# A change to a kernel

A Trainium2 kernel in raw Bass. Each change is traced through the code before it is run; then its result is given, and at the end why.

## The inputs

From the reference program:

~~~python
D_MODEL = 1024
BATCH = 1
SEQ = 256
DEPTH = 1
HEAD_DIM = 64
N_DIFF_HEADS = D_MODEL // 256
DIFF_WIDTH = N_DIFF_HEADS * 2 * HEAD_DIM
N_NAT_HEADS = D_MODEL // 128
NAT_WIDTH = N_NAT_HEADS * HEAD_DIM
MIX_WIDTH = DIFF_WIDTH + NAT_WIDTH
GRID_W = 64
NAT_KH_MAX = 8
NAT_KW = 16
Q_BLOCK = 128
N_EXPERTS = 32
TOP_K = 4
D_FF_EXPERT = D_MODEL
SWIGLU_LIMIT = 7.0
SWIGLU_ALPHA = 1.702
MOE_BLOCK = 128
RMS_EPS = 1e-6
DEPTH_2 = 2
N_ATT_HEADS = 8
ATT_WIDTH = N_ATT_HEADS * HEAD_DIM
N_CONV_GROUPS = 8
CONV_WIDTH = 512
MIX_WIDTH_2 = ATT_WIDTH + CONV_WIDTH
IN_COLS = 4 * ATT_WIDTH + 4 * CONV_WIDTH
CONV_K = 3
DILATED_CONFIGS = ((128, 1), (512, 4), (2048, 16))
NUM_BUCKETS = 32
MAX_DISTANCE = 1024
EPS = 1e-6
NEG = -1e30
FORCE_SCORE = 1e4
SB_HEADS = 8
SB_W = SB_HEADS * HEAD_DIM
NSA_HEADS = 8
NSA_GROUPS = 2
NSA_HPG = NSA_HEADS // NSA_GROUPS
NSA_W = NSA_HEADS * HEAD_DIM
NSA_KV_W = NSA_GROUPS * HEAD_DIM
CMP_LEN = 32
CMP_STRIDE = 16
SEL_BLOCK = 64
SEL_TOPN = 4
def setup_inputs(seed=0):
    out = dict(first_inputs(seed))
    for name, value in second_inputs(seed + 1).items():
        if name != "x":
            out[name + "_2"] = value
    for name, value in third_inputs(seed + 2).items():
        if name != "x":
            out[name + "_3"] = value
    return out
def setup_inputs(seed=0):
    import zlib
    import numpy as np
    out = dict(_drawn_inputs(seed))
    spreads = {}
    factors = {'g_pre_mix': 3.369,
     'g_post_mix': 2.96,
     'lam_k1': 4.096,
     'lam_q2': 4.107,
     'g_subln': 2.759,
     'nat_rpb': 4.662,
     'g_post_ffn': 7.256,
     'b_router': 3.089,
     'b1': 8.0,
     'b2': 8.0,
     'post_norm_g_2': 2.689,
     'norm_mix_3': 8.0,
     'norm_ffn_3': 64.0,
     'nsa_cmp_pe_3': 40.928,
     'hgrn_norm_3': 23.129,
     'norm_final_3': 7.753}
    for name, (base, spread) in spreads.items():
        noise = np.random.default_rng([zlib.crc32(name.encode()), seed]).standard_normal(out[name].shape)
        drawn = base * np.exp(spread * noise) if base else spread * noise
        out[name] = jnp.asarray(drawn.astype(out[name].dtype))
    for name, factor in factors.items():
        out[name] = (out[name] * factor).astype(out[name].dtype)
    return out
~~~

## The kernel

This version passes the check below. Parts that the changes do not touch are left out, as marked.

~~~python
from contextlib import ExitStack
import numpy as np
import concourse.bass as bass
from concourse import mybir
F32 = mybir.dt.float32
U32 = mybir.dt.uint32
ALU = mybir.AluOpType
ACT = mybir.ActivationFunctionType
AX = mybir.AxisListType.X
ADD, SUB, MUL, MAX, MIN = ALU.add, ALU.subtract, ALU.mult, ALU.max, ALU.min
D = 1024
EPS = 1e-6
NEG = -1e30
NE = 32
CAP = 64
class Queue:
    def __init__(self, sem, chained):
        self.sem, self.n, self.prog, self.seen, self.chained, self.vals = sem, 0, [], {}, chained, {}
    def last(self):
        return (self.sem, self.n)
    def wait(self, *toks):
        for sem, val in toks:
            if val > self.seen.get(sem.name, 0):
                self.seen[sem.name] = val
                self.prog.append(lambda e, s=sem, v=val: e.wait_ge(s, v))
    def op(self, fn, *toks, sig=True, chain=None):
        if self.chained if chain is None else chain:
            self.wait(self.last())
        self.wait(*toks)
        if not sig:
            self.prog.append(fn)
            return None
        self.n += 1
        self.prog.append(lambda e, f=fn: f(e).then_inc(self.sem, 1))
        return (self.sem, self.n)
    def load_value(self, key, ap, *toks):
        self.wait(*toks)
# ... lines 38 to 57 left out
class Loads:
    def __init__(self, q, sems):
        self.q, self.sems, self.n = q, sems, 0
    def start(self, out, in_, *toks):
        sem = self.sems[self.n % len(self.sems)]
        val = 16 * (self.n // len(self.sems))
        self.n += 1
        self.q.wait(*toks, (sem, val))
        self.q.prog.append(lambda e: e.dma_start(out, in_).then_inc(sem, 16))
        return (sem, val + 16)
class Ring:
    def __init__(self, bufs):
        self.bufs, self.idle = list(bufs), [(j, ()) for j in range(len(bufs))]
    def take(self):
        assert self.idle, "every buffer is in use"
        j, readers = self.idle.pop(0)
        return j, self.bufs[j], readers
    def free(self, j, *toks):
        self.idle.append((j, toks))
    def add(self, buf, *toks):
        self.bufs.append(buf)
        self.idle.insert(0, (len(self.bufs) - 1, toks))
    def drop(self, n):
        keep = len(self.bufs) - n
        assert len(self.idle) == len(self.bufs)
        self.gone = [t for j, toks in self.idle if j >= keep for t in toks]
        self.idle = [x for x in self.idle if x[0] < keep]
        self.bufs = self.bufs[:keep]
# ... lines 86 to 97 left out
def finish(steps):
    for _ in steps:
        pass
def constants():
# ... lines 102 to 105 left out
    parts = {}
# ... lines 107 to 109 left out
    cs = np.clip(c - 8, 0, 48)
    inside = (c[None, :] >= cs[:, None]) & (c[None, :] < cs[:, None] + 16)
    parts["nat"] = np.tile(np.where(inside, 0.0, NEG), (2, 4))
# ... lines 113 to 127 left out
    parts["slots"] = np.tile(np.arange(64.0), (128, 2))
    parts["iota16"] = np.tile(np.arange(16.0), (128, 1))
    parts["iota128"] = np.tile(np.arange(128.0), (128, 1))
# ... lines 131 to 134 left out
    return np.ascontiguousarray(np.concatenate(list(parts.values()), axis=1).astype(np.float32)), at
def bucket_index():
    rel = np.arange(-255, 256)
# ... lines 138 to 209 left out
def program(nc, ins, con_at, out):
    ctx = ExitStack()
    with ctx:
# ... lines 213 to 216 left out
        T = Queue(sem("s_pe"), False)
        V = Queue(sem("s_dve"), True)
        A = Queue(sem("s_act"), True)
        G = Queue(sem("s_pool"), True)
        S = Queue(sem("s_sp"), False)
        ld = Loads(S, [sem(f"s_ld{i}") for i in range(16)])
        X_ = sb("X", 2048)
        H_ = sb("H", 2048)
        HT_ = sb("HT", 2048)
# ... lines 226 to 229 left out
        ar = sb("ar", AR)
        X = X_[:, :].rearrange("p (q d) -> p q d", q=2)
        H = H_[:, :].rearrange("p (q d) -> p q d", q=2)
        HT = HT_[:, :].rearrange("p (k t) -> p k t", k=8)
        banks = Ring([ctx.enter_context(nc.psum_tensor(f"ps{i}", [128, 512], F32)) for i in range(8)])
        wr = Ring([wbuf[:, i * 4096:(i + 1) * 4096] for i in range(4)])
# ... lines 236 to 241 left out
        def col(n=1):
            used[0] += n
            assert used[0] <= 1024
            return sc[:, used[0] - n:used[0]]
        def arena(start, sizes):
            out_, o = [], start
            for n in sizes:
                out_.append(ar[:, o:o + n])
                o += n
            assert o <= AR, o
            return out_
        def fence():
            toks = [q.last() for q in (T, V, A, G)]
            for q in (T, V, A, G):
                q.wait(*toks)
            return toks
        def tt(q, o, a, b, op, *w):
            return q.op(lambda e: e.tensor_tensor(o, a, b, op), *w)
        def ts(q, o, a, s1, s2, op0, op1, *w):
            if op1 is None:
                return q.op(lambda e: e.tensor_scalar(o, a, s1, None, op0), *w)
            return q.op(lambda e: e.tensor_scalar(o, a, s1, s2, op0, op1), *w)
        def stt(o, a, s, b, op0, op1, *w):
            return V.op(lambda e: e.scalar_tensor_tensor(out=o, in0=a, scalar=s, in1=b, op0=op0, op1=op1), *w)
        def act(o, a, f, *w, scale=1.0, bias=0.0, accum=None):
            if accum is not None:
                return A.op(lambda e: e.activation(o, a, f, bias=bias, scale=scale, accum_out=accum), *w)
            return A.op(lambda e: e.activation(o, a, f, bias=bias, scale=scale), *w)
        def copy(q, o, a, *w):
            if q is A:
                return A.op(lambda e: e.activation(o, a, ACT.Copy), *w)
            return q.op(lambda e: e.tensor_copy(o, a), *w)
        def recip(o, a, *w):
            return V.op(lambda e: e.reciprocal(o, a), *w)
        def reduce(o, a, op, *w):
            return V.op(lambda e: e.tensor_reduce(o, a, AX, op), *w)
        def fill(q, o, v, *w):
            return q.op(lambda e: e.memset(o, v), *w)
        def mm(o, l, r, *w, start=True, stop=True, sig=False):
            return T.op(lambda e: e.matmul(o, l, r, start=start, stop=stop), *w, sig=sig)
        def tr(o, a, *w, sig=False):
            n = a.shape[0]
            return T.op(lambda e: e.transpose(o, a, ident[0:n, 0:n]), *w, sig=sig)
        def load_w(src, n=4096):
            j, buf, rel = wr.take()
            return j, buf[:, 0:n], ld.start(buf[:, 0:n], src, *rel)
        def row(name, a=0, b=None):
            r = ins[name][0:1, a:b if b is not None else ins[name].shape[1]]
            return bass.AP(r.tensor, r.offset, [[0, 128], [1, r.shape[1]]])
        def rows_steps(chunks, lhs, sink, *w, width=512, nk=8):
            for c, src in enumerate(chunks):
                j, buf, tok = load_w(src, nk * width)
# ... lines 294 to 303 left out
        def cols_steps(src, rhs, sink, *w):
            j, buf, tok = load_w(src)
# ... lines 306 to 327 left out
        def transposed(src, dst, *w, nk=8):
            for q in range(2):
                for k0 in range(0, nk, 4):
                    b, ps, rel = banks.take()
                    for k in range(k0, k0 + 4):
                        t = tr(ps[:, (k - k0) * 128:(k - k0 + 1) * 128], src[:, q, k * 128:k * 128 + 128], *rel, *w,
                               sig=(k == k0 + 3))
                    banks.free(b, copy(A, dst[:, k0:k0 + 4, q * 128:q * 128 + 128],
                                       ps[:, :].rearrange("p (k t) -> p k t", k=4), t))
            return A.last()
        def rstd_of(src, tmp, *w):
            s, m, r, o = col(2), col(2), col(2), col(2)
            for q in range(2):
                act(tmp, src[:, q, :], ACT.Square, *w, accum=s[:, q:q + 1])
            t = ts(V, m, s, 1.0 / D, EPS, MUL, ADD, A.last())
            t = act(r, m, ACT.Sqrt, t)
            recip(o, r, t)
            return o
        def normed(r, gain, shift, *w):
            for q in range(2):
                t = stt(H[:, q, :], X[:, q, :], r[:, q:q + 1], gain, MUL, MUL, *w)
                if shift is not None:
                    t = tt(V, H[:, q, :], H[:, q, :], shift, ADD)
            return transposed(H, HT, t)
        def add_normed(tmp, gain, *w):
            r = rstd_of(H, tmp, *w)
            for q in range(2):
                stt(H[:, q, :], H[:, q, :], r[:, q:q + 1], gain, MUL, MUL)
                tt(V, X[:, q, :], X[:, q, :], H[:, q, :], ADD)
            return V.last()
        def to_H(c, q, ps, t):
            return copy(A, H[:, q, c * 512:c * 512 + 512], ps[:, :], t)
        def sigmoid_of(o, a, *w):
            return act(o, a, ACT.Sigmoid, *w)
        t_con = ld.start(con[:, :], ins["con"])
        t_x = ld.start(X_[:, :], ins["x"])
        cc, cs = col(16), col(16)
        t_c = ld.start(cc, ins["ccol"])
        for q in (T, V, A, G):
# ... lines 367 to 375 stand in the diff
                b, ps, rel = banks.take()
                for k in range(8):
                    tp = mm(ps[:, :], CB[:, k, :], wv[:, k, :], tok, t, *rel, start=(k == 0), stop=(k == 7), sig=(k == 7))
                wr.free(j, tp)
                o = MOD[:, c * 512:c * 512 + 512]
                banks.free(b, tt(V, o, o, ps[:, :], ADD, tp, tb))
                yield
        def softmax(s, n, r, *w, gate=None):
            m, z = col(2), col(2)
            reduce(m, s, MAX, *w)
            t = ts(V, m, m, -0.125, None, MUL, None)
            yield
            for q in range(2):
                t2 = act(s[:, q, :], s[:, q, :], ACT.Exp, t, scale=0.125, bias=m[:, q:q + 1], accum=z[:, q:q + 1])
            yield
            recip(r, z, t2)
        def turned(s, pt_ring, t, n=256):
            b, ps, rel = banks.take()
            for kt in range(2):
                for q in range(2):
                    tp = tr(ps[:, kt * 256 + q * 128:kt * 256 + q * 128 + 128], s[:, q, kt * 128:kt * 128 + 128],
                            t, *rel, sig=(kt == 1 and q == 1))
            j, pt, prel = pt_ring.take()
            tc = copy(A, pt, ps[:, :], tp, *prel)
            banks.free(b, tc)
            return j, pt, tc, tp
        def scores(qT, kT, head, *w, khead=None):
            kh = head if khead is None else khead
            o = 64 * (head % 2)
            b, ps, rel = banks.take()
            for q in range(2):
                t = mm(ps[:, q * 256:q * 256 + 256], qT[o:o + 64, (head // 2) * 256 + q * 128:(head // 2) * 256 + q * 128 + 128],
                       kT[o:o + 64, (kh // 2) * 256:(kh // 2) * 256 + 256], *rel, *w, sig=(q == 1))
            return b, ps[:, :].rearrange("p (q k) -> p q k", q=2), t
        def attention_one():
            MOD, dq, dk, nq, nk, dv, nv, MIXf, O, SS, PP, CBf, GA = arena(0, [6144] + [1024] * 6 + [2048, 1024, 5 * 512, 3 * 512,
# ... lines 412 to 418 stand in the diff
            MIX = MIXf.rearrange("p (k t) -> p k t", k=8)
            r = rstd_of(X, H[:, 0, :])
            t = normed(r, sc1, sh1, V.last(), A.last())
            cols_of(ins["win"][0], HT, cols_to(dq), t)
            cols_of(ins["win"][1], HT, cols_to(dk))
            def rows_to(dst, n=512):
                return lambda c, q, ps, t: copy(A, dst[:, q * n:q * n + n], ps[:, 0:n], t)
            rows_of([ins["win"][2]], HT, rows_to(dv))
            def more_projections():
                yield from cols_steps(ins["win"][3], HT, cols_to(nq))
# ... lines 429 to 435 stand in the diff
            lv, gs = O[:, 0:256], H[:, 0, 0:128]
            t_l = ld.start(lv, row("lam"), *[q.last() for q in (T, V, A, G)])
            t_gs = ld.start(gs, row("gsub"))
            ls, lam = col(2), col(1)
            lp = H[:, 0, 128:256].rearrange("p (m d) -> p m d", m=2)
            lw = lv.rearrange("p (m c d) -> p m c d", m=2, c=2)
            tt(V, lp, lw[:, :, 0, :], lw[:, :, 1, :], MUL, t_l)
            t = reduce(ls, lp, ADD)
            t = act(ls, ls, ACT.Exp, t)
            tt(V, lam, ls[:, 0:1], ls[:, 1:2], SUB, t)
            ts(V, lam, lam, 0.2, None, ADD, None)
            ts(V, gs, gs, 0.8, None, MUL, None, t_gs)
            S2 = Ring([SS[:, i * 512:i * 512 + 512] for i in range(5)])
            P2 = Ring([PP[:, i * 512:i * 512 + 512] for i in range(3)])
            O4 = O.rearrange("p (q h e) -> p q h e", q=2, h=4)
            def diff(h):
                maps = []
                for m in range(2):
# ... lines 454 to 458 left out
                    maps.append((j, s, col(2)))
                    yield
                for j, s, r in maps:
                    yield from softmax(s, 256, r)
                s0, s1, r0, r1 = maps[0][1], maps[1][1], maps[0][2], maps[1][2]
                for q in range(2):
                    ts(V, s1[:, q, :], s1[:, q, :], r1[:, q:q + 1], lam, MUL, MUL)
# ... lines 466 to 523 left out
        def route(MOD):
            sh2, sc2 = MOD[:, 3 * D:4 * D], MOD[:, 4 * D:5 * D]
            WR, BR, GT, LG, RP, EX = arena(6144, [256, 32, 64, 64, 64, 64])
            t_w = ld.start(WR, ins["wr"], *[q.last() for q in (T, V, A, G)])
# ... lines 528 to 532 left out
            for q in range(2):
                for k in range(8):
                    t2 = mm(ps[:, q * 32:q * 32 + 32], HT[:, k, q * 128:q * 128 + 128], wv[:, k, :], t, t_w, *rel,
# ... lines 536 to 541 left out
            top, nm, z = col(16), col(2), col(2)
            ti, tf = col(16).bitcast(U32), col(16)
# ... lines 544 to 562 left out
        def experts(MOD, gates, chosen):
            gt2 = MOD[:, 5 * D:6 * D]
            ALLQ = (T, V, A, G)
# ... lines 566 to 571 left out
            now = [q.last() for q in ALLQ]
# ... lines 573 to 609 left out
            for q in ALLQ:
                q.wait(*more[0][2], *more[1][2], t_b1, t_pl)
# ... lines 612 to 634 left out
            def up(e, x, bg, bl, tm_r, xe_r, eb):
                jx, xe, tx = x
                bufs = []
                for gl, bk in ((0, bg), (1, bl)):
# ... lines 639 to 649 left out
                    if gl == 0:
# ... lines 651 to 654 left out
                        t_s = act(s, g, ACT.Sigmoid, tg, scale=1.702)
# ... lines 656 to 660 left out
            def turn(a, bk, at_r, tm_r):
# ... lines 662 to 666 left out
                ja, at, rel = at_r.take()
# ... lines 668 to 670 left out
            def down(e, a, bk, y_r, at_r):
                ja, at, ta = a
# ... lines 673 to 730 left out
            for e in range(NE + 1):
                if e < NE:
                    for q in ALLQ:
                        q.load_value(e, cnt[0:1, e:e + 1])
                    W[e] = [load_w(ins["w1"][4 * e + c]) for c in range(2)]
                    W[e] += [load_w(ins["w1"][4 * e + c]) for c in range(2, 4)]
# ... lines 737 to 739 left out
                    ebs.free(je, T.last())
                    for j, _, _ in W[e]:
                        wr.free(j, T.last())
# ... lines 743 to 745 left out
                    W[e] += [load_w(ins["w2"][2 * e + c]) for c in range(2)]
# ... lines 747 to 749 left out
                    break
                if prev is not None:
                    scatter(prev[0], 0, prev[1], (banks, banks), sgs, sts, ys)
                second_half_more(e)
                for j, _, _ in W[e][4:]:
                    wr.free(j, T.last())
                prev = (e, y)
# ... lines 757 to 780 stand in the diff
            cols_of(w[1], HT, cols_to(k_))
            rows_of([w[2]], HT, lambda c, q, ps, t: copy(A, v_[:, q * 512:q * 512 + 512], ps[:, :], t))
            t_qkv = A.last()
            jn, BNb, t_nb = load_w(ins["relb"])
            BN = BNb.rearrange("p (h q k) -> p h q k", h=8, q=2)
            S2 = Ring([SS[:, i * 512:i * 512 + 512] for i in range(4)])
            P2 = Ring([PP[:, i * 512:i * 512 + 512] for i in range(3)])
            cw = CW.rearrange("p (l k m) -> p l k m", l=2, k=3)
            uz = u.rearrange("p (m t) -> p m t", m=4)
            def gates_and_convolution():
                yield from cols_steps(w[4], HT, cols_to(u))
                yield from cols_steps(w[6], HT, cols_to(cg))
                t_z = tt(G, u, u, cg, MUL, A.last())
                yield from cols_steps(w[5], HT, cols_to(bg))
                yield from cols_steps(w[7], HT, cols_to(gc))
                cv = H[:, 1, :].rearrange("p (m t) -> p m t", m=4)
                for m in range(4):
                    w0, w1, w2 = (cw[:, n, k, m:m + 1] for k in range(3))
                    ts(V, cv[:, m, :], uz[:, m, :], w1, None, MUL, None, t_z, t_cw)
                    stt(cv[:, m, 1:256], uz[:, m, 0:255], w0, cv[:, m, 1:256], MUL, ADD)
                    stt(cv[:, m, 0:255], uz[:, m, 1:256], w2, cv[:, m, 0:255], MUL, ADD)
                t_cv = V.last()
                yield from cols_steps(w[3], HT, cols_to(ga))
                sg, sa = cg, H[:, 0, :]
                t_sg = act(sg, gc, ACT.Sigmoid, t_z)
                t_sa = act(sa, ga, ACT.Sigmoid)
                tt(G, gc, gc, sg, MUL, t_sg)
# ... lines 808 to 813 stand in the diff
                s = s.rearrange("p (q k) -> p q k", q=2)
                banks.free(b, stt(s, BN[:, h, :, :], 8.0, ps, MUL, ADD, t, t_nb, *rel))
                tt(V, s, s, C("dil").rearrange("p (q k) -> p q k", q=2), ADD)
                yield
                r = col(2)
                yield from softmax(s, 256, r)
                for q in range(2):
                    t = ts(V, s[:, q, :], s[:, q, :], r[:, q:q + 1], None, MUL, None)
# ... lines 822 to 826 left out
                for kt in range(2):
                    t = mm(ps[:, 0:256], v_[:, kt * 512 + (h // 2) * 128:kt * 512 + (h // 2) * 128 + 128],
                           pt[:, kt * 256:kt * 256 + 256], tc, *rel, start=(kt == 0), stop=(kt == 1), sig=(kt == 1))
                P2.free(jp, t)
                o = 64 * (h % 2)
                banks.free(b, copy(V, MIX[o:o + 64, h // 2, :], ps[o:o + 64, 0:256], t))
            interleave([dilated(h) for h in range(8)], 3, gates_and_convolution())
# ... lines 834 to 847 stand in the diff
            P2 = Ring([PP[:, i * 512:i * 512 + 512] for i in range(4)])
            def region(off, sizes):
                o, res = off, []
                for n in sizes:
                    res.append(R[:, o:o + n])
                    o += n
                assert o <= 9 * 1024
                return res
            def rows_to(dst, n=512, lo=0, hi=512):
                return lambda c, q, ps, t: copy(A, dst[:, q * n:q * n + n], ps[:, lo:hi], t)
            sq, sk, sv, ON, SX, nq, kv, vr = region(0, [1024, 1024, 1024, 256, 3 * 1024, 1024, 1024, 560])
            def next_projections():
                yield from cols_steps(W[3], HT, cols_to(nq))
                yield from cols_steps(W[4], HT, cols_to(kv))
                yield from rows_steps([ins["kvr3"]], HT, rows_to(vr, 280, 0, 280), width=280)
            cols_of(W[0], HT, cols_to(sq), t_h)
            cols_of(W[1], HT, cols_to(sk))
            rows_of([W[2]], HT, rows_to(sv))
            t_sb = A.last()
            fill(V, ON, 1.0)
            SB = Ring([SX[:, i * 1024:i * 1024 + 1024] for i in range(3)])
            before = C("before").rearrange("p (q k) -> p q k", q=2)
            def stick(h):
# ... lines 871 to 875 left out
                banks.free(b, ts(V, s, ps, 0.125, None, MUL, None, t, *rel, *xrel))
                t = stt(L, s, -1.0, s, MUL, MIN)
                yield
                act(L, L, ACT.Exp, t)
                yield
                t = act(L, L, ACT.Ln, bias=1.0)
# ... lines 882 to 911 left out
            now = [q.last() for q in (T, V, A, G)]
# ... lines 913 to 930 left out
            for g in range(2):
                o = 64 * g
                T.wait(T.last())
                for j in range(32):
                    t2 = mm(ps[0:64, g * 16:g * 16 + 15], wc[o:o + 64, 0, j, :], xp[o:o + 64, 0, :, j], t, t_wc, *rel,
# ... lines 936 to 940 left out
            for g in range(2):
                o = 64 * g
                T.wait(T.last())
                for j in range(32):
                    t2 = mm(ps[0:15, g * 64:g * 64 + 64], xp[o:o + 64, 1, :, j], wc[o:o + 64, 1, j, :], t, *rel,
# ... lines 946 to 952 left out
            def nsa(g, p):
# ... lines 954 to 960 left out
                jc, c, crel = cz.take()
# ... lines 962 to 1010 left out
            A.wait(t_kc)
# ... lines 1012 to 1015 left out
            now = [q.last() for q in (T, V, A, G)]
# ... lines 1017 to 1042 left out
            for h in range(4):
                q_, k_, f_ = (a[:, h * 256:h * 256 + 256] for a in (qh, kh, fh))
                fill(V, SF, 1.0, T.last())
                for grp in range(2):
                    j, buf, rel = hb.take()
# ... lines 1048 to 1063 left out
                    for s in range(2):
# ... lines 1065 to 1068 left out
                        pv = ps[:, :].rearrange("p (l t) -> p l t", l=4)
# ... lines 1070 to 1084 left out
                iv = [ih[:, s * 512 + h * 128:s * 512 + h * 128 + 128] for s in range(2)]
                mm(ps[:, 0:128], at[:, 0, 0:128], iv[0], t, t_i, *rel)
                mm(ps[:, 128:256], at[:, 0, 128:256], iv[0], start=True, stop=False)
                t = mm(ps[:, 128:256], at[:, 1, 0:128], iv[1], start=False, stop=True, sig=True)
                ov = OH.rearrange("p (q h e) -> p q h e", q=2, h=4)
                banks.free(b, copy(V, ov[:, :, h, :], ps[:, 0:256].rearrange("p (q e) -> p q e", q=2), t))
            finish(merge_gates)
            sqv, so = KQ[:, 0:1024].rearrange("p (g e) -> p g e", g=8), col(8)
            Og = OH.rearrange("p (g e) -> p g e", g=8)
            t_hn = ld.start(SS[:, 0:512], row("gains3", 3 * D, 3 * D + 512), T.last(), V.last())
            tt(V, sqv, Og, Og, MUL, T.last())
            reduce(so, sqv, ADD)
            t = ts(V, so, so, 1.0 / 128, EPS, MUL, ADD)
            t = act(so, so, ACT.Sqrt, t)
            recip(so, so, t)
# ... lines 1100 to 1110 left out
            fence()
            for n in range(3):
                def merge(c, q, ps, t, n=n):
                    o, g = H[:, q, c * 512:c * 512 + 512], gm[:, q, n, c * 512:c * 512 + 512]
                    if n == 0:
                        return tt(V, o, ps[:, :], g, MUL, t)
                    t = tt(V, g, ps[:, :], g, MUL, t)
                    tt(V, o, o, g, ADD)
                    return t
                rows_of([ins["wbr3"][2 * n + c] for c in range(2)], OT[:, n, :, :], merge, t_ot, V.last(), nk=4)
            transposed(H, HT, V.last())
            def residual(c, q, ps, t):
                o = X[:, q, c * 512:c * 512 + 512]
                return tt(V, o, o, ps[:, :], ADD, t)
# ... lines 1125 to 1136 stand in the diff
            QT = QTf.rearrange("p (m t) -> p m t", m=8)
# ... lines 1138 to 1270 stand in the diff
        S.wait(t_o)
        @block.sync
        def _(e):
            S.run(e)
        @block.gpsimd
        def _(e):
            G.run(e)
        @block.scalar
        def _(e):
            A.run(e)
        @block.tensor
        def _(e):
            T.run(e)
        @block.vector
        def _(e):
            V.run(e)
def kernel(**inputs):
    import concourse.bacc as bacc
    from concourse.bass_utils import run_bass_kernel_spmd
# ... lines 1290 to 1292 left out
    ins = {k: nc.dram_tensor(k + "_in", v.shape, F32, kind="ExternalInput").ap() for k, v in arrays.items()}
    out = nc.dram_tensor("out", (128, 2 * D), F32, kind="ExternalOutput").ap()
    program(nc, ins, con_at, out)
    r = run_bass_kernel_spmd(nc, [{k + "_in": v for k, v in arrays.items()}], core_ids=[0])
    return r.results[0]["out"].reshape(128, 2, D).transpose(1, 0, 2).reshape(1, 256, D)
~~~

## The check

Each version is built for the chip and then run in the instruction-level simulator with its race detector on. The run must end, and the outputs must be finite and agree with the reference within bounds. A version can fail by a data race, a semaphore race, a deadlock, NaN or inf, wrong values, a read of memory that it has not written, or a refusal by the build. The simulator fills memory that was never written with NaN and refuses most reads of bytes that still belong to an earlier tile.

## Change 1, to the kernel above

~~~diff
--- before.py
+++ after.py
@@ -367,9 +367,10 @@
             q.wait(t_con, t_x)
         t = act(cs, cc, ACT.Sigmoid, t_c)
         t_cs = tt(V, cs, cs, cc, MUL, t)
-        def modulation(chunks, MOD, CB, c0, bias, *w):
+        def spread_condition(CB, c0, *w):
+            return copy(G, CB, cs[:, c0:c0 + 8].rearrange("p (k o) -> p k o", o=1).to_broadcast([128, 8, 128]), t_cs, *w)
+        def modulation(chunks, MOD, CB, t, bias, *w):
             tb = ld.start(MOD, bias, *w)
-            t = copy(V, CB, cs[:, c0:c0 + 8].rearrange("p (k o) -> p k o", o=1).to_broadcast([128, 8, 128]), t_cs, *w)
             for c, src in enumerate(chunks):
                 j, buf, tok = load_w(src)
                 wv = buf.rearrange("p (k n) -> p k n", k=8)
@@ -412,7 +413,8 @@
                                                                                    1024, 4096])
             CB = CBf.rearrange("p (k n) -> p k n", k=8)
             t_g = ld.start(GA, row("gains"))
-            finish(modulation([ins["ada"][c] for c in range(6)], MOD[:, 0:3072], CB, 0, row("b_ada", 0, 3072)))
+            t_cb = spread_condition(CB, 0)
+            finish(modulation([ins["ada"][c] for c in range(6)], MOD[:, 0:3072], CB, t_cb, row("b_ada", 0, 3072)))
             sh1, sc1, gt1, sh2, sc2, gt2 = (MOD[:, i * D:i * D + D] for i in range(6))
             stt(sc1, sc1, 1.0, GA[:, 0:D], ADD, MUL, t_g)
             tt(V, gt1, gt1, GA[:, D:2 * D], MUL)
@@ -429,7 +431,7 @@
                 yield from cols_steps(ins["win"][4], HT, cols_to(nk))
                 yield from rows_steps([ins["win"][5]], HT, rows_to(nv))
             def more_modulation():
-                yield from modulation([ins["ada"][c] for c in range(6, 12)], MOD[:, 3072:6144], CB, 0, row("b_ada", 3072, 6144))
+                yield from modulation([ins["ada"][c] for c in range(6, 12)], MOD[:, 3072:6144], CB, t_cb, row("b_ada", 3072, 6144))
                 stt(sc2, sc2, 1.0, GA[:, 2 * D:3 * D], ADD, MUL)
                 tt(V, gt2, gt2, GA[:, 3 * D:4 * D], MUL)
             t_qkv = A.last()
@@ -757,24 +759,30 @@
             for i in range(2):
                 banks.free(more[i][0], V.last(), A.last(), T.last())
             wr.drop(2)
-            fence()
+            toks = fence()
             copy(V, H_[:, :], ACf)
             add_normed(TMf[:, 0:1024], gt2, V.last())
-            fence()
-        def layer_two(n):
-            MOD, GA, CBf = arena(0, [3072, 2048, 1024])
+            return toks
+        def modulation_two(n, toks):
+            MOD, = arena(20072 - 3072 if n else 0, [3072])
+            GA, CBf = arena(20072, [2048, 1024])
+            t_g = ld.start(GA, row("gains2", 2048 * n, 2048 * n + 2048), *toks)
             CB = CBf.rearrange("p (k n) -> p k n", k=8)
-            now = [q.last() for q in (T, V, A, G)]
-            t_g = ld.start(GA, row("gains2", 2048 * n, 2048 * n + 2048), *now)
-            finish(modulation([ins["ada2"][6 * n + c] for c in range(6)], MOD, CB, 8, row("b_ada2", 3072 * n, 3072 * n + 3072), *now))
-            sh, scl, gt = (MOD[:, i * D:i * D + D] for i in range(3))
+            t_cb = spread_condition(CB, 8, *toks)
+            yield from modulation([ins["ada2"][6 * n + c] for c in range(6)], MOD, CB, t_cb,
+                                  row("b_ada2", 3072 * n, 3072 * n + 3072), *toks)
+            scl, gt = MOD[:, D:2 * D], MOD[:, 2 * D:3 * D]
             stt(scl, scl, 1.0, GA[:, 0:D], ADD, MUL, t_g)
             tt(V, gt, gt, GA[:, D:2 * D], MUL)
-            fence()
+        def layer_two(n, toks):
+            MOD, = arena(20072 - 3072 if n else 0, [3072])
+            sh, scl, gt = (MOD[:, i * D:i * D + D] for i in range(3))
+            r = rstd_of(X, H[:, 0, :], V.last())
+            if n == 0:
+                finish(modulation_two(0, toks))
             q_, k_, v_, ga, u, bg, cg, gc, MIXf, SS, PP, CW = arena(3072, [1024] * 8 + [2048, 4 * 512, 3 * 512, 24])
             MIX = MIXf.rearrange("p (k t) -> p k t", k=8)
-            t_cw = ld.start(CW, ins["conv"], V.last(), G.last())
-            r = rstd_of(X, H[:, 0, :])
+            t_cw = ld.start(CW, ins["conv"], V.last(), G.last(), *toks)
             t = normed(r, scl, sh, A.last())
             w = [ins["win2"][8 * n + c] for c in range(8)]
             cols_of(w[0], HT, cols_to(q_), t)
@@ -808,6 +816,8 @@
                 tt(G, gc, gc, bg, MUL)
                 tt(G, MIX[:, 4:8, :], cv, gc.rearrange("p (m t) -> p m t", m=4), MUL, t_cv)
                 tt(G, ga, ga, sa, MUL, t_sa)
+                if n == 0:
+                    yield from modulation_two(1, [q.last() for q in (T, V, A, G)])
             def dilated(h):
                 b, ps, t = scores(q_, k_, h, t_qkv)
                 j, s, rel = S2.take()
@@ -834,14 +844,14 @@
             wr.free(jn, V.last())
             tt(V, MIX[:, 0:4, :], MIX[:, 0:4, :], ga.rearrange("p (m t) -> p m t", m=4), MUL, G.last())
             rows_of([ins["wout2"][2 * n + c] for c in range(2)], MIX, to_H, V.last(), G.last())
+            toks = fence()
             add_normed(SS[:, 0:1024], gt, A.last())
-            fence()
-        def mixer_three():
+            return toks
+        def mixer_three(toks):
             OTf, GM, G3, SS, PP, R = arena(0, [3 * 1024, 6144, 1024, 4 * 512, 4 * 512, 9 * 1024])
             OT = OTf.rearrange("p (b m t) -> p b m t", b=3, m=4)
-            now = [q.last() for q in (T, V, A, G)]
-            t_g = ld.start(G3, row("gains3", 0, D), *now)
-            r = rstd_of(X, H[:, 0, :])
+            r = rstd_of(X, H[:, 0, :], V.last())
+            t_g = ld.start(G3, row("gains3", 0, D), *toks)
             t_h = normed(r, G3, None, t_g, A.last())
             W = [ins["win3"][c] for c in range(15)]
             S2 = Ring([SS[:, i * 512:i * 512 + 512] for i in range(4)])
@@ -1125,12 +1135,12 @@
             rows_of([ins["wout3"][c] for c in range(2)], HT, residual, A.last())
             fence()
         def peer():
-            NJ = 64
-            GTf, SK, G3, QTf, KE, TI = arena(0, [NJ * 256, 2048, 1024, 2048, 128, 3 * 256])
-            RT, = arena(16384 + 2048 + 1024 + 2048 + 128 + 768, [2176])
+            NJ = 32
+            BUFf, SK, QTf, W1, W2, KE, TI = arena(0, [2 * NJ * 256, 2048, 2048, 1800, 256, 128, 3 * 256])
+            G3 = QTf[:, 0:1024]
             now = [q.last() for q in (T, V, A, G)]
             t_g = ld.start(G3, row("gains3", D, 2 * D), *now)
-            t_k = ld.start(KE, ins["keys"])
+            t_k = ld.start(KE, ins["keys"], *now)
             r = rstd_of(X, H[:, 0, :])
             normed(r, G3, None, t_g, A.last())
             fence()
@@ -1138,133 +1148,169 @@
             for c in range(2):
                 cols_of(ins["wq3"][c], HT, cols_to(QTf[:, c * 1024:c * 1024 + 1024]), A.last())
             t_q = A.last()
-            Hf = H_[:, :]
-            W1, W2, W3 = GTf[:, 0:2048], GTf[:, 2048:4096], GTf[:, 4096:6144]
+            W3 = H_[:, :]
             TI3 = TI.rearrange("p (n t) -> p n t", n=3)
             iota16 = C("iota16")
-            for q in range(2):
-                sv = SK.rearrange("p (h a k) -> p h a k", h=8, a=2)
-                for a in range(2):
-                    for h0 in (0, 4):
+            accs = [banks.take() for _ in range(4)]
+            first_rel = [r for a in accs for r in a[2]]
+            buf = [BUFf[:, i * NJ * 256:(i + 1) * NJ * 256] for i in range(2)]
+            read = [[], []]
+            filled = {}
+            def best_keys():
+                for q in range(2):
+                    sv = SK.rearrange("p (h a k) -> p h a k", h=8, a=2)
+                    for a in range(2):
+                        for h0 in (0, 4):
+                            b, ps, rel = banks.take()
+                            for hh in range(4):
+                                t = mm(ps[:, hh * 128:hh * 128 + 128], QT[64 * a:64 * a + 64, h0 + hh, q * 128:q * 128 + 128],
+                                       KE[64 * a:64 * a + 64, :], t_q, t_k, *rel, sig=(hh == 3))
+                            banks.free(b, copy(A, sv[:, h0:h0 + 4, a, :], ps[:, :].rearrange("p (h k) -> p h k", h=4), t, V.last()))
+                    t_s = A.last()
+                    top = W1[:, 0:256].rearrange("p (h a k) -> p h a k", h=8, a=2)
+                    ti = W1[:, 256:512].bitcast(U32).rearrange("p (h a k) -> p h a k", h=8, a=2)
+                    tf = W1[:, 512:768].rearrange("p (h a k) -> p h a k", h=8, a=2)
+                    cand = W2.rearrange("p (i j) -> p i j", i=16)
+                    best = W1[:, 768:896].rearrange("p (h k) -> p h k", h=8)
+                    pos = W1[:, 896:1024].bitcast(U32).rearrange("p (h k) -> p h k", h=8)
+                    ph = W1[:, 1024:1152]
+                    pl = W1[:, 1152:1280]
+                    def top16(vals, idx, src):
+                        V.op(lambda e: e.max(vals[:, 0:8], src), t_s)
+                        V.op(lambda e: e.max_index(idx[:, 0:8], vals[:, 0:8], src))
+                        V.op(lambda e: e.match_replace(src, vals[:, 0:8], src, -3e38))
+                        V.op(lambda e: e.max(vals[:, 8:16], src))
+                        V.op(lambda e: e.max_index(idx[:, 8:16], vals[:, 8:16], src))
+                    for h in range(8):
+                        for a in range(2):
+                            top16(top[:, h, a, :], ti[:, h, a, :], sv[:, h, a, :])
+                        if h % 2:
+                            yield
+                    copy(V, tf, ti)
+                    for h in range(8):
+                        t0 = top[:, h, 0, :].rearrange("p (k o) -> p k o", o=1).to_broadcast([128, 16, 16])
+                        t1 = top[:, h, 1, :].rearrange("p (o k) -> p o k", o=1).to_broadcast([128, 16, 16])
+                        tt(V, cand, t0, t1, ADD)
+                        top16(best[:, h, :], pos[:, h, :], W2)
+                        if h % 2:
+                            yield
+                    U = W1[:, 896:1024].bitcast(U32)
+                    pu = W1[:, 1280:1408].bitcast(U32)
+                    ts(V, pu, U, 4, None, ALU.logical_shift_right, None)
+                    copy(V, ph, pu)
+                    ts(V, pu, U, 15, None, ALU.bitwise_and, None)
+                    copy(V, pl, pu)
+                    res = W1[:, 1408:1792].rearrange("p (n s) -> p n s", n=3)
+                    for n, px in enumerate((ph, pl)):
+                        pv = px.rearrange("p (s o) -> p s o", o=1).to_broadcast([128, 128, 16])
+                        iv = iota16.rearrange("p (o r) -> p o r", o=1).to_broadcast([128, 128, 16])
+                        eq = W3.rearrange("p (s r) -> p s r", r=16)
+                        tt(V, eq, pv, iv, ALU.is_equal)
+                        for h in range(8):
+                            tv = tf[:, h, n, :].rearrange("p (o r) -> p o r", o=1).to_broadcast([128, 16, 16])
+                            eh = eq[:, h * 16:h * 16 + 16, :]
+                            tt(V, eh, eh, tv, MUL)
+                        reduce(res[:, n, :], eq, ADD)
+                        yield
+                    gt, gz, gm_ = res[:, 2, :].rearrange("p (h k) -> p h k", h=8), col(8), W1[:, 1792:1800]
+                    ts(V, gm_, best[:, :, 0:1].rearrange("p h k -> p (h k)"), -1.0, None, MUL, None)
+                    for h in range(8):
+                        t = act(gt[:, h, :], best[:, h, :], ACT.Exp, V.last(), bias=gm_[:, h:h + 1], accum=gz[:, h:h + 1])
+                    recip(gz, gz, t)
+                    tt(V, gt, gt, gz.rearrange("p (h o) -> p h o", o=1).to_broadcast([128, 8, 16]), MUL)
+                    b, ps, rel = banks.take()
+                    for n in range(3):
+                        t = tr(ps[:, n * 128:n * 128 + 128], res[:, n, :], V.last(), *rel, sig=(n == 2))
+                    t = copy(V, TI3[:, :, q * 128:q * 128 + 128], ps[:, 0:384].rearrange("p (n t) -> p n t", n=3), t)
+                    banks.free(b, t)
+            def hidden(part):
+                o = buf[part % 2].rearrange("p (j t) -> p j t", j=NJ)
+                for jc in range(part * NJ // 4, (part + 1) * NJ // 4):
+                    ju, wu, tu = load_w(ins["u"][jc])
+                    uv = wu.rearrange("p (j k i) -> p j k i", j=4, k=8)
+                    for jj in range(0, 4, 2):
                         b, ps, rel = banks.take()
-                        for hh in range(4):
-                            t = mm(ps[:, hh * 128:hh * 128 + 128], QT[64 * a:64 * a + 64, h0 + hh, q * 128:q * 128 + 128],
-                                   KE[64 * a:64 * a + 64, :], t_q, t_k, *rel, sig=(hh == 3))
-                        banks.free(b, copy(A, sv[:, h0:h0 + 4, a, :], ps[:, :].rearrange("p (h k) -> p h k", h=4), t, V.last()))
-                t_s = A.last()
-                top = W1[:, 0:256].rearrange("p (h a k) -> p h a k", h=8, a=2)
-                ti = W1[:, 256:512].bitcast(U32).rearrange("p (h a k) -> p h a k", h=8, a=2)
-                tf = W1[:, 512:768].rearrange("p (h a k) -> p h a k", h=8, a=2)
-                cand = W2.rearrange("p (h i j) -> p h i j", h=8, i=16)
-                best = W1[:, 768:896].rearrange("p (h k) -> p h k", h=8)
-                pos = W1[:, 896:1024].bitcast(U32).rearrange("p (h k) -> p h k", h=8)
-                ph = W1[:, 1024:1152]
-                pl = W1[:, 1152:1280]
-                def top16(vals, idx, src):
-                    V.op(lambda e: e.max(vals[:, 0:8], src), t_s)
-                    V.op(lambda e: e.max_index(idx[:, 0:8], vals[:, 0:8], src))
-                    V.op(lambda e: e.match_replace(src, vals[:, 0:8], src, -3e38))
-                    V.op(lambda e: e.max(vals[:, 8:16], src))
-                    V.op(lambda e: e.max_index(idx[:, 8:16], vals[:, 8:16], src))
-                for h in range(8):
-                    for a in range(2):
-                        top16(top[:, h, a, :], ti[:, h, a, :], sv[:, h, a, :])
-                copy(V, tf, ti)
-                for h in range(8):
-                    t0 = top[:, h, 0, :].rearrange("p (k o) -> p k o", o=1).to_broadcast([128, 16, 16])
-                    t1 = top[:, h, 1, :].rearrange("p (o k) -> p o k", o=1).to_broadcast([128, 16, 16])
-                    tt(V, cand[:, h, :, :], t0, t1, ADD)
-                    top16(best[:, h, :], pos[:, h, :], W2[:, h * 256:h * 256 + 256])
-                U = W1[:, 896:1024].bitcast(U32)
-                pu = W1[:, 1280:1408].bitcast(U32)
-                ts(V, pu, U, 4, None, ALU.logical_shift_right, None)
-                copy(V, ph, pu)
-                ts(V, pu, U, 15, None, ALU.bitwise_and, None)
-                copy(V, pl, pu)
-                res = W1[:, 1408:1792].rearrange("p (n s) -> p n s", n=3)
-                for n, px in enumerate((ph, pl)):
-                    pv = px.rearrange("p (s o) -> p s o", o=1).to_broadcast([128, 128, 16])
-                    iv = iota16.rearrange("p (o r) -> p o r", o=1).to_broadcast([128, 128, 16])
-                    eq = W3.rearrange("p (s r) -> p s r", r=16)
-                    tt(V, eq, pv, iv, ALU.is_equal)
-                    for h in range(8):
-                        tv = tf[:, h, n, :].rearrange("p (o r) -> p o r", o=1).to_broadcast([128, 16, 16])
-                        eh = eq[:, h * 16:h * 16 + 16, :]
-                        tt(V, eh, eh, tv, MUL)
-                    reduce(res[:, n, :], eq, ADD)
-                gt, gz, gm_ = res[:, 2, :].rearrange("p (h k) -> p h k", h=8), col(8), W1[:, 1792:1800]
-                ts(V, gm_, best[:, :, 0:1].rearrange("p h k -> p (h k)"), -1.0, None, MUL, None)
-                for h in range(8):
-                    t = act(gt[:, h, :], best[:, h, :], ACT.Exp, V.last(), bias=gm_[:, h:h + 1], accum=gz[:, h:h + 1])
-                recip(gz, gz, t)
-                tt(V, gt, gt, gz.rearrange("p (h o) -> p h o", o=1).to_broadcast([128, 8, 16]), MUL)
-                b, ps, rel = banks.take()
-                for n in range(3):
-                    t = tr(ps[:, n * 128:n * 128 + 128], res[:, n, :], V.last(), *rel, sig=(n == 2))
-                t = copy(V, TI3[:, :, q * 128:q * 128 + 128], ps[:, 0:384].rearrange("p (n t) -> p n t", n=3), t)
-                banks.free(b, t)
-            fence()
-            GT = GTf.rearrange("p (j t) -> p t j", j=NJ)
-            GJ = GTf.rearrange("p (j t) -> p j t", j=NJ)
+                        for n in range(2):
+                            for k in range(8):
+                                t = mm(ps[:, n * 256:n * 256 + 256], uv[:, jj + n, k, :], HT[:, k, :], tu, *rel,
+                                       start=(k == 0), stop=(k == 7), sig=(k == 7))
+                        j = jc * 4 + jj - part * NJ
+                        banks.free(b, act(o[:, j:j + 2, :], ps[:, :].rearrange("p (j t) -> p j t", j=2), ACT.Gelu, t,
+                                          *read[part % 2]))
+                        yield
+                    wr.free(ju, T.last())
+                filled[part] = A.last()
             i128 = C("iota128")
-            oi = Ring([RT[:, i * 128:i * 128 + 128] for i in range(4)])
-            oj = Ring([RT[:, 512 + i * 128:512 + i * 128 + NJ] for i in range(4)])
-            ab = Ring([RT[:, 1024 + i * 256:1024 + i * 256 + 256] for i in range(4)])
-            accs = [banks.take() for _ in range(4)]
-            small = Ring([x[1] for x in [banks.take() for _ in range(4)]])
-            first_rel = [r for a in accs for r in a[2]]
-            for part in range(128 // NJ):
-                for t0 in range(0, 256, 8):
-                    b, ps, rel = small.take()
-                    for t_ in range(t0, t0 + 8):
+            oi = Ring([SK[:, i * 128:i * 128 + 128] for i in range(8)])
+            oj = Ring([SK[:, 1024 + i * NJ:1024 + i * NJ + NJ] for i in range(8)])
+            def weigh(part):
+                g = buf[part % 2].rearrange("p (j t) -> p t j", j=NJ)
+                for t0 in range(0, 256, 16):
+                    b, ps, rel = banks.take()
+                    for t_ in range(t0, t0 + 16):
                         ji, oib, irel = oi.take()
                         jj, ojb, jrel = oj.take()
-                        t1 = ts(V, oib, i128, TI3[:, 0, t_:t_ + 1], TI3[:, 2, t_:t_ + 1], ALU.is_equal, MUL, *irel)
-                        t2 = ts(G, ojb, i128[:, part * NJ:part * NJ + NJ], TI3[:, 1, t_:t_ + 1], None, ALU.is_equal, None, *jrel)
-                        tp = mm(ps[:, (t_ - t0) * NJ:(t_ - t0) * NJ + NJ], oib, ojb, t1, t2, *rel, *first_rel, sig=True)
+                        t1 = ts(V, oib, i128, TI3[:, 0, t_:t_ + 1], TI3[:, 2, t_:t_ + 1], ALU.is_equal, MUL, *irel, *t_best)
+                        t2 = ts(G, ojb, i128[:, part * NJ:part * NJ + NJ], TI3[:, 1, t_:t_ + 1], None, ALU.is_equal, None, *jrel,
+                                *t_best)
+                        tp = mm(ps[:, (t_ - t0) * NJ:(t_ - t0) * NJ + NJ], oib, ojb, t1, t2, *rel, sig=True)
                         oi.free(ji, tp)
                         oj.free(jj, tp)
-                    small.free(b, copy(A, GT[:, t0:t0 + 8, :], ps[:, :].rearrange("p (t j) -> p t j", j=NJ), tp))
-                t_gt = A.last()
+                        if t_ % 8 == 7:
+                            if t_ == t0 + 15:
+                                o = g[:, t0:t0 + 16, :]
+                                banks.free(b, tt(V, o, o, ps[:, :].rearrange("p (t j) -> p t j", j=NJ), MUL, tp, filled[part]))
+                            yield
+            def spread(part, t_w):
+                a = buf[part % 2].rearrange("p (j t) -> p j t", j=NJ)
                 for jc in range(part * NJ // 4, (part + 1) * NJ // 4):
-                    ju, wu, tu = load_w(ins["u"][jc])
                     jv, wv, tv = load_w(ins["v"][jc])
-                    uv = wu.rearrange("p (j k i) -> p j k i", j=4, k=8)
                     vv = wv.rearrange("p (j d) -> p j d", j=4)
-                    ready = []
                     for jj in range(4):
-                        b, ps, rel = small.take()
-                        for k in range(8):
-                            t = mm(ps[:, 0:256], uv[:, jj, k, :], HT[:, k, :], tu, *rel, start=(k == 0), stop=(k == 7), sig=(k == 7))
-                        ja, a, arel = ab.take()
-                        t = act(a, ps[:, 0:256], ACT.Gelu, t, *arel)
-                        small.free(b, t)
-                        t = tt(V, a, a, GJ[:, jc * 4 + jj - part * NJ, :], MUL, t, t_gt)
-                        ready.append((ja, a, t))
-                    wr.free(ju, T.last())
-                    for jj, (ja, a, t) in enumerate(ready):
                         for q in range(2):
                             for c in range(2):
-                                tp = mm(accs[2 * q + c][1][:, :], a[:, q * 128:q * 128 + 128], vv[:, jj, c * 512:c * 512 + 512],
-                                        t, tv, start=(jc == 0 and jj == 0), stop=(jc == 31 and jj == 3), sig=(c == 1 and q == 1))
-                        ab.free(ja, tp)
+                                tp = mm(accs[2 * q + c][1][:, :], a[:, jc * 4 + jj - part * NJ, q * 128:q * 128 + 128],
+                                        vv[:, jj, c * 512:c * 512 + 512], t_w, tv, *first_rel,
+                                        start=(jc == 0 and jj == 0), stop=(jc == 31 and jj == 3), sig=(c == 1 and q == 1))
+                        yield
                     wr.free(jv, tp)
-                fence()
+                read[part % 2] = [tp]
+            parts = 128 // NJ
+            h01 = (step for part in range(2) for step in hidden(part))
+            for _ in best_keys():
+                next(h01, None)
+            V.wait(T.last())
+            G.wait(V.last())
+            t_best = [V.last()]
+            while 0 not in filled:
+                next(h01)
+            for _ in weigh(0):
+                next(h01, None)
+            finish(h01)
+            for part in range(parts):
+                w = weigh(part + 1) if part + 1 < parts else iter(())
+                for _ in spread(part, V.last()):
+                    next(w, None)
+                finish(w)
+                if part + 2 < parts:
+                    finish(hidden(part + 2))
+            tp = T.last()
             for q in range(2):
                 for c in range(2):
                     o = X[:, q, c * 512:c * 512 + 512]
                     tt(V, o, o, accs[2 * q + c][1][:, :], ADD, tp)
             fence()
+            G3 = W1[:, 0:1024]
             t_g = ld.start(G3, row("gains3", 2 * D, 3 * D), *[q.last() for q in (T, V, A, G)])
             r = rstd_of(X, H[:, 0, :])
             for q in range(2):
                 stt(X[:, q, :], X[:, q, :], r[:, q:q + 1], G3, MUL, MUL, t_g)
         MOD = attention_one()
         gates, chosen = route(MOD)
-        experts(MOD, gates, chosen)
-        layer_two(0)
-        layer_two(1)
-        mixer_three()
+        toks = experts(MOD, gates, chosen)
+        toks = layer_two(0, toks)
+        toks = layer_two(1, toks)
+        mixer_three(toks)
         peer()
         ring = [q.last() for q in (T, V, A, G)]
         t_o = ld.start(out, X_[:, :], *ring)
~~~

### Trace

1. Hunks in order.
- `spread_condition`: the `CB` broadcast moves from V to G; `modulation` takes the token `t`.
- `attention_one`: one `t_cb` serves both halves; the second copy is removed.
- `experts` tail: last `fence()` removed, `toks` returned.
- `modulation_two`, `layer_two`: `MOD` at 0 (n=0) or 17000 (n=1); `GA`, `CBf` at 20072; `rstd_of` moved up; a fence removed.
- `gates_and_convolution`: runs `modulation_two(1, ...)` during layer 0.
- `layer_two` tail: fence moved before `add_normed`; `mixer_three(toks)`.
- `peer`: `NJ` 32, new arena, `G3` aliases `QTf` then `W1`, `W3 = H_`, four banks held, generators `best_keys`, `hidden`, `weigh`, `spread`.

2. `spread_condition`. `cs` and `CB` are SBUF, legal on G; the copy waits on `t_cs` and the matmuls wait on `t`. `CBf` has its own range in `attention_one`, so it survives to the second half.

3. `experts` tail. `add_normed(TMf[:, 0:1024], gt2, V.last())` reads `gt2`, arena 5120..6144, on V after `toks`. Does layer 0 overwrite it? The layer arena from 3072 gives `q_` 3072, `k_` 4096, `v_` 5120. `v_` is written by A after matmuls that follow `normed`, on chained V behind `add_normed`; closed. The `MOD` load covers 0..3072 only and waits on `toks`. `GA` lands at 20072..22120 and `CBf` at 22120..23144, waiting only on `toks`. The offset of `TMf`, which A writes after `toks`, is in lines left out.

4. Layer arena: 3072+8192 = 11264; `MIXf` to 13312, `SS` to 15360, `PP` to 16896, `CW` to 16920. `MOD` for n=1 is 17000..20072, disjoint. `AR`: the old `peer` reached 22400+2176 = 24576; new totals are 23144 and 16384+2048+2048+1800+256+128+768 = 23432, both below.

5. `rstd_of(X, H[:, 0, :], V.last())`: A writes `H` after V's `add_normed` has finished with `H` and `X`. `normed(r, scl, sh, A.last())` runs on chained V after the `stt` on `scl`, which carries `t_g` and follows the adds that waited on `tb`. For n=1, `modulation_two(1)` gets `last()` of all four queues, covering V's reads of `GA` and T's reads of `CB` (the last modulation matmul signals). Ring `wr`: `jn` holds one of four buffers and the side generator holds one at a time, in `modulation` freed before its `yield`.

6. `layer_two` tail. A writes `SS[:, 0:1024]` (13312..14336) after `toks`, and V reads `gt`. Layer 1's `CW` load at 16896 waits on `toks`, past the convolution. In `mixer_three`, `G3` is 3072+6144 = 9216..10240, loaded after `toks`; it overlaps neither `SS` scratch nor `gt` at 19048..20072. `R` starts at 14336 and is written behind `add_normed`.

7. `peer` start. `G3 = QTf[:, 0:1024]` is read by V in `normed`; the `fence()` after it precedes the `cols_to(QTf...)` writes. `W3 = H_` is written by V after that fence, which covers the transposes of `H`. `cand = W2` is 256 wide, 16×16, reused on chained V. `W1` needs 1800 and has 1800.

8. Banks in `best_keys`. Four banks go to `accs`, four remain. Each user frees before yielding, except `weigh`, which holds one across the `yield` at `t0+7`; `hidden` then takes another. For `a=0` the operands start at partition 0, for `a=1` at 64: different row tiles. The Trainium skill, "PSUM — Partial Sum Buffer", forbids different row tiles on one bank at once. The four takes per `q` use four different banks, each taken with `rel`, the previous reader's token.

9. Second `q`. The A copy into `sv` waits on `V.last()`, taken after all q=0 `top16` work. Does V rewrite `W1` while T transposes `res`? The V copy into `TI3` waits on the transpose token, and V is chained, so q=1 writes follow. A's Exp reads of `best` are closed by `recip(gz, gz, t)`. `t_s = A.last()` may include Gelus, which only adds waiting.

10. Step counts. `best_keys` yields 4+4+2 per `q`, 20 in all. `hidden` yields 8×2 = 16 per part. `filled[0]` is set on the 17th `next`, before part 1 issues its first Gelu, so it names part 0's last. `weigh(0)` yields 32 times, exhausting the remaining 12 steps; `filled[1]` is set on the 33rd `next`, before `weigh(1)`.

11. `hidden` packs two groups in one bank, columns 0..256 then 256..512. The same page says `first_mm` clears bits, not data; group 0 has ended before group 1 starts, and matmuls complete in order, so its sums stay. The Gelu waits on the `n=1, k=7` token. Index: part 1, `jc=8`, `jj=0` gives `j=0`; `jc=15`, `jj=2` gives 30..32.

12. `oi`, `oj` alias `SK`: `oi` 0..1024, `oj` 1024..1280. Earlier accesses are A's copies and V's `top16`. V is ordered by its chain and the `t_s` wait; G by `G.wait(V.last())` and `t_best`, transitively after A's copies. `TI3` is written by V before `t_best`. Reuse waits on `tp`. The bank holds 16×32 = 512 columns, single matmuls on disjoint columns.

13. `weigh` multiply: `tt(V, o, o, ps, MUL, tp, filled[part])` has one PSUM input; `g` is `p t j`, matching the bank's `(t j)`. It computes gelu×gate at `[j, t]`, as the old `GJ` product did.

14. Main loop. `spread(part, V.last())` evaluates its argument at the call, after `weigh(part)` is finished and before `weigh(part+1)` starts, so `t_w` covers exactly the needed writes. Part 0: `spread` reads `buf[0]` while `weigh(1)` writes `buf[1]`. After the 32nd yield the generator resumes, frees `jv` and sets `read[0]`; `hidden(2)` is then run and its Gelus wait on it. That matmul followed `t_w`, so V's writes to `buf[0]` are covered too. Part 1 mirrors this; parts 2 and 3 launch no `hidden`, and part 3 has an empty `w`. `start` is at `jc==0, jj==0`, `stop` at `jc==31, jj==3`, with `first_rel` waited.

15. Deadlock. Every wait names a token already issued, and queues run in program order, so no cycle forms. At the end `tp = T.last()` is the last `spread` matmul, signalled at `c==1, q==1`. The final `G3 = W1[:, 0:1024]` load waits on all queues after the fence.

16. Weighing. No printed line shows a fault. Open points are the placement of `TMf` against the `GA`, `CB` and `MOD` writes that wait only on `toks`, and the unprinted `interleave`. The riskiest printed access is the Gelu rewrite of `buf[part % 2]`, closed by `*read[part % 2]`. The forecast is a pass, with a data race the likeliest alternative.

Verdict before the run: it passes the check (chance of passing: 66 in 100).

### Result

The version passed the check.

## Why change 1 passed

A near version failed with a data race:

~~~text
RaceCondition: Single-core race (core 0)
READ(ar) without proper synchronization with prior op WRITE(ar) which is Pool instruction #6, but this READ is only synchronized with Pool instructions through #5.
Prior Instruction I-989 :  PL TensorCopy wait:S[s_pool]>=1 out=[dt.float32@ar_set+19456:[[24576, 128], [1, 1024]]] in=[dt.float32@sc_set+16:[[1024, 128], [1, 8], [0, 128]]]  update:S[s_pool]++1
Current Instruction I-10382 :  PE Matmult wait:S[s_pool]>=1 out=[dt.float32@ps0_set:[[512, 128], [1, 512]]] in=[dt.float32@wbuf_set:[[16384, 128], [1, 512]], dt.float32@ar_set+19456:[[24576, 128], [1, 128]]] start_tensor_calc=True stop_tensor_calc=False tile_size=(128, 128) tile_position=(0, 0) 
~~~

From that version to this one (the hunks that bear on the fault; one other is left out):

~~~diff
--- before.py
+++ after.py
@@ -368,7 +368,8 @@
         t = act(cs, cc, ACT.Sigmoid, t_c)
         t_cs = tt(V, cs, cs, cc, MUL, t)
-        def modulation(chunks, MOD, CB, c0, bias, *w):
+        def spread_condition(CB, c0, *w):
+            return copy(G, CB, cs[:, c0:c0 + 8].rearrange("p (k o) -> p k o", o=1).to_broadcast([128, 8, 128]), t_cs, *w)
+        def modulation(chunks, MOD, CB, t, bias, *w):
             tb = ld.start(MOD, bias, *w)
-            t = copy(G, CB, cs[:, c0:c0 + 8].rearrange("p (k o) -> p k o", o=1).to_broadcast([128, 8, 128]), t_cs, *w)
             for c, src in enumerate(chunks):
                 j, buf, tok = load_w(src)
@@ -413,5 +414,6 @@
             CB = CBf.rearrange("p (k n) -> p k n", k=8)
             t_g = ld.start(GA, row("gains"))
-            finish(modulation([ins["ada"][c] for c in range(6)], MOD[:, 0:3072], CB, 0, row("b_ada", 0, 3072)))
+            t_cb = spread_condition(CB, 0)
+            finish(modulation([ins["ada"][c] for c in range(6)], MOD[:, 0:3072], CB, t_cb, row("b_ada", 0, 3072)))
             sh1, sc1, gt1, sh2, sc2, gt2 = (MOD[:, i * D:i * D + D] for i in range(6))
             stt(sc1, sc1, 1.0, GA[:, 0:D], ADD, MUL, t_g)
@@ -430,5 +432,5 @@
                 yield from rows_steps([ins["win"][5]], HT, rows_to(nv))
             def more_modulation():
-                yield from modulation([ins["ada"][c] for c in range(6, 12)], MOD[:, 3072:6144], CB, 0, row("b_ada", 3072, 6144))
+                yield from modulation([ins["ada"][c] for c in range(6, 12)], MOD[:, 3072:6144], CB, t_cb, row("b_ada", 3072, 6144))
                 stt(sc2, sc2, 1.0, GA[:, 2 * D:3 * D], ADD, MUL)
                 tt(V, gt2, gt2, GA[:, 3 * D:4 * D], MUL)
~~~

The fragile place is `CB` in `attention_one`, once its broadcast moved from V to G.

In the near version `modulation` still began with `copy(G, CB, ...)`, so `more_modulation` wrote `CB` a second time with no `*w`. By `Queue.op`, that copy waited only on G's chain and `t_cs`, and nothing tied it to TensorE. The rule is in the Trainium skill, "Trainium Architecture — The Big Picture": engines are ordered only through semaphores.

The message fits. `ar_set+19456` is `CBf` (6144+6144+2048+1024+2560+1536 = 19456), and `sc_set+16` is `cs` at `c0` 0. I-989 waits on `S[s_pool]>=1`, so it is likely the second copy, chained behind the first. I-10382 also waits only on `>=1` and starts a group in `ps0`, so it is likely the first modulation matmul.

In the original kernel the second copy ran on chained V, behind `tt(V, o, o, ps[:, :], ADD, tp, tb)`, which had waited for those matmuls.

The passing version writes `CB` once, `t_cb = spread_condition(CB, 0)`, and passes `t_cb` to both halves. No rewrite remains, and each read waits on the only write. Both copies carried the same values; the effect of that race on a chip was not run.

The trace in hindsight. Steps 1 and 2 decided it: "the second copy is removed", and the matmuls wait on `t`. Step 2 never asked what a second copy on G would lack against TensorE's reads; step 5 made that check only for `modulation_two(1, ...)`. Step 16 named the Gelu rewrite as riskiest, while the near version broke at `CB`.

Step 3 left `TMf` open, and step 16 left `interleave` open; the race detector reported nothing for either. Step 5's "freed before its `yield`" is printed only for `modulation`. Step 4 inferred `AR` from 24576, which matches the row step in the message.

To carry over. When a write moves to another engine, list the earlier readers that the old engine's chain had already waited for. Check that every repeat of that write now carries their token or has been removed.
